# A change to a kernel

A Trainium2 kernel in Tile. Each change is traced through the code before it is run; then its result is given, and at the end why.

## The inputs

From the reference program:

~~~python
D_MODEL = 2048
BATCH = 1
SEQ = 256
DEPTH = 1
GRID_W = 64
CTX_LEN = 256
NORM_EPS = 1e-6
RW_HEADS = 16
RW_HEAD_DIM = 64
RW_WIDTH = RW_HEADS * RW_HEAD_DIM
RW_DECAY_RANK = 96
RW_ICLR_RANK = 96
RW_GATE_RANK = 64
RW_GN_EPS = 64e-5
RW_COLS = 3 * RW_WIDTH + 2 * RW_DECAY_RANK + 2 * RW_ICLR_RANK + RW_GATE_RANK
RW_SPLITS = (RW_WIDTH, 2 * RW_WIDTH, 3 * RW_WIDTH, 3 * RW_WIDTH + 2 * RW_DECAY_RANK,
             3 * RW_WIDTH + 2 * RW_DECAY_RANK + 2 * RW_ICLR_RANK)
GDN_HEADS = 8
GDN_HEAD_DIM = 128
GDN_WIDTH = GDN_HEADS * GDN_HEAD_DIM
GDN_CONV = 5
GDN_CHUNK = 64
GDN_CONV_COLS = 3 * GDN_WIDTH
GDN_AB_COLS = 4 * GDN_HEADS
GATE_COLS = 2 * D_MODEL
IN_SPLITS = (RW_COLS, RW_COLS + GDN_CONV_COLS, RW_COLS + GDN_CONV_COLS + GDN_WIDTH,
             RW_COLS + GDN_CONV_COLS + GDN_WIDTH + GDN_AB_COLS)
N_IN = IN_SPLITS[-1] + GATE_COLS
FFN_HIDDEN = -(-8 * D_MODEL // (3 * 256)) * 256
kernel_name = 'hybrid_rwkv7_gdn_dit_block'
~~~

The reference program's inputs, by name, type and shape:

~~~text
x: float32 [1, 256, 2048]
c: float32 [1, 2048]
ctx: float32 [1, 256, 2048]
c_ctx: float32 [2048]
w_ada: float32 [1, 2048, 12288]
b_ada: float32 [1, 12288]
norm1_w: float32 [1, 2048]
w_in: float32 [1, 2048, 11744]
rw_mu: float32 [1, 3520]
rw_w0: float32 [1, 2, 1024]
rw_w2: float32 [1, 2, 96, 1024]
rw_a0: float32 [1, 2, 1024]
rw_a2: float32 [1, 2, 96, 1024]
rw_g2: float32 [1, 64, 1024]
rw_k_k: float32 [1, 1024]
rw_k_a: float32 [1, 1024]
rw_r_k: float32 [1, 16, 64]
rw_ln_w: float32 [1, 1024]
rw_ln_b: float32 [1, 1024]
gdn_conv_w: float32 [1, 5, 3072]
gdn_a_log: float32 [1, 2, 8]
gdn_dt_bias: float32 [1, 2, 8]
gdn_norm_w: float32 [1, 128]
merge_p_a: float32 [1, 1024, 2048]
merge_p_b: float32 [1, 1024, 2048]
w_out: float32 [1, 2048, 2048]
norm2_w: float32 [1, 2048]
ffn_w_gate_up: float32 [1, 2048, 11264]
ffn_w_down: float32 [1, 5632, 2048]
final_norm_w: float32 [2048]
~~~

## The kernel

This version passes the check below. Parts that the changes do not touch are left out, as marked.

~~~python
import itertools
from contextlib import ExitStack
import numpy as np
import concourse.bacc as bacc
import concourse.bass as bass
import concourse.tile as tile
from concourse import mybir
from concourse.bass_utils import run_bass_kernel_spmd
F32 = mybir.dt.float32
F32R = mybir.dt.float32r
AF = mybir.ActivationFunctionType
ALU = mybir.AluOpType
PSUM = bass.MemoryType.PSUM
DRAM = bass.MemoryType.DRAM
P = 128
D = 2048
KT = D // P
T = 256
HID = 5632
NH = HID // P
NPAIR = 8
NGH = 8
DECAY = 0.6065306597126334
GATES_A, GATES_B = ((6, 3, 0, 2, 3, 3, 1, 3), (3, 0, 0, 0, 0, 2, 6, 8))
LAT = dict(dma=2.4, hop=0.3, own=0.1, grp=32, crank=-1, cg=4, turn=0.13)
LNEXP = "natural_log_exp_and_others"
SIGM = "sigmoid_and_others"
UNIT = 64 * 64 + 64
_C = {}
# ... lines 30 to 35 left out
NC_COLS = _n
_P = {}
# ... lines 38 to 43 left out
NP_COLS = _n
def const_array():
    c = np.zeros((P, NC_COLS), np.float32)
    def put(name, a):
        lo, hi = _C[name]
        c[:, lo:hi] = np.asarray(a, np.float32).reshape(P, hi - lo)
# ... lines 50 to 57 left out
    same = (i % 16)[:, None] == np.arange(16)[None]
# ... lines 59 to 68 left out
class Places:
    def __init__(self, pool, arena, *tags):
        self.pool, self.slots, at = pool, {}, 0
        for tag, n, bufs in tags:
            self.slots[tag] = itertools.cycle([arena[:, at + n * i:at + n * i + n] for i in range(bufs)])
            at += n * bufs
    def tile(self, shape, dtype, tag=None, name=None, bufs=1):
        tag = tag or name
        if tag not in self.slots:
            return self.pool.tile(shape, dtype, tag=tag, name=name, bufs=bufs)
        t = next(self.slots[tag])[:, :int(np.prod(shape[1:]))]
        ax = "abcd"[:len(shape) - 1]
        return t.rearrange(f"p ({' '.join(ax)}) -> p {' '.join(ax)}", **dict(zip(ax, shape[1:])))
HOP = LAT['hop']
class Op:
    def __init__(self, lane, cost, call, kind=None):
        self.lane, self.cost, self.call, self.kind = lane, cost, call, kind
class Lane:
    def __init__(self, engine, fixed, each, own, psum=0.0):
        self.engine, self.fixed, self.each, self.own, self.psum = engine, fixed, each, own, psum
    def __getattr__(self, name):
        def op(out, *a, **k):
            if name == "preload_act_table_set":
                return Op(self, 1.3, lambda: self.engine.preload_act_table_set(out))
            if name == "dma_start":
                return Op(self, 0.6 if self.each > 0.002 else 0.33, lambda: self.engine.dma_start(out, *a))
            n = int(np.prod(out.shape[1:]))
            kind = "full"
            if name == "transpose" and len(a) == 2:
                cost = 0.109
            elif name == "matmul":
                rows, m = a[0].shape[0], out.shape[0]
                if a[0].dtype == F32R:
                    cost, kind = 0.0035 + 0.000448 * n, "split"
                elif rows <= 64 and m <= 64:
                    cost, kind = 0.026 if rows < 64 else max(0.06, 0.05 + 0.00015 * n), (rows, m)
                elif m <= 64:
                    cost, kind = 0.085 if m == 64 else 0.12, (rows, m)
                else:
                    cost = (0.0054 + 0.00167 * n) * (1.22 if rows == 96 else 1)
            else:
                psum = a and getattr(a[0], "tensor", None) is not None and "PSum" in type(a[0].tensor).__name__
                cost = (self.psum if psum else self.fixed) + self.each * n
                if name == "tensor_tensor_scan":
                    cost *= 1.9
                elif name == "scalar_tensor_tensor" and not psum:
                    cost *= 1.2
            return Op(self, cost, lambda: getattr(self.engine, name)(out, *a, **k), kind)
        return op
class Loads:
    def __init__(self, queue):
        self.queue, self.free = queue, 0.0
    def __call__(self, out, src, slow=1.0):
        self.queue.dma_start(out, src)
        cost = int(np.prod(out.shape)) * 4 / 360e3 * slow
        self.free = max(self.free, weave.now) + cost
        return self.free + LAT["dma"] - weave.now
class Issued(Loads):
    def __call__(self, out, src, slow=1.0):
        yield self.queue.dma_start(out, src)
        cost = int(np.prod(out.shape)) * 4 / 360e3 * slow
        self.free = max(self.free, weave.now) + cost
        return self.free + LAT["dma"] - weave.now
class Banks:
    def __init__(self, pool, tag, n):
        self.pool, self.tag, self.free = pool, tag, [0.0] * n
    def tile(self):
        return self.pool.tile([P, 512], F32, tag=self.tag, name=self.tag)
class Weave:
    def __init__(self):
        self.work, self.free, self.done, self.now, self.kind = [], {}, {}, 0.0, "split"
    def add(self, rank, gen, at=None):
        now = self.now
        w = [rank, gen, None, now if at is None else at, None, None]
        self.work.append(w)
        self.step(w, None)
        self.now = now
# ... lines 146 to 160 left out
    def there(self, w):
        x = w[5]
        if isinstance(x, tuple) and isinstance(x[0], Banks):
            return len(x[0].free) >= len(x)
        return bool(x.free) if isinstance(x, Banks) else x in self.done
    def take(self, w):
        x = w[5]
        w[5] = None
        if isinstance(x, tuple) and isinstance(x[0], Banks):
            w[3] = max([w[3]] + [b.free.pop(0) for b in x])
            return [b.tile() for b in x]
        if isinstance(x, Banks):
            w[3] = max(w[3], x.free.pop(0))
            return x.tile()
        w[3] = max(w[3], self.done[x] + HOP)
    def ready(self, *name):
        self.done[name] = self.now
    def release(self, banks):
        banks.free.append(self.now)
# ... lines 180 to 220 left out
def emit(ctx: ExitStack, tc, A, out, dbg=None):
    nc = tc.nc
    V, S, G, Q = nc.vector, nc.scalar, nc.gpsimd, nc.sync
    E = nc.tensor
    global weave
    weave = Weave()
    dq = Loads(Q)
    e, v, s = Lane(E, 0.0, 0.0, 0.0), Lane(V, 0.07, 0.00104, LAT["own"], 0.13), Lane(S, 0.09, 0.00086, LAT["own"], 0.165)
    g = Lane(G, 0.06, 0.0024, LAT["own"])
    aq = Issued(s)
    ent = ctx.enter_context
    cst = ent(tc.tile_pool(name="cst", bufs=1))
    wp = ent(tc.tile_pool(name="wp", bufs=2))
    pmm = ent(tc.tile_pool(name="pmm", bufs=3, space=PSUM))
    pa = ent(tc.tile_pool(name="pa", bufs=2, space=PSUM))
    pi = ent(tc.tile_pool(name="pi", bufs=1, space=PSUM))
    psq = ent(tc.tile_pool(name="psq", bufs=2, space=PSUM))
    dpool = ent(tc.tile_pool(name="dpool", bufs=1, space=DRAM))
    C = cst.tile([P, NC_COLS], F32, name="C")
    Q.dma_start(C, A["consts"])
    PR = cst.tile([P, NP_COLS], F32, name="PR")
    Q.dma_start(PR, A["prm"])
    def c_(name):
        return C[:, _C[name][0]:_C[name][1]]
    def p_(name, i=None, rows=P):
        lo, hi = _P[name]
        if i is None:
            return PR[:rows, lo:hi]
        return PR[:rows, lo + i:lo + i + 1]
# ... lines 250 to 256 left out
    mmb, pab, pib, psb = Banks(pmm, "mm", 3), Banks(pa, "pa", 2), Banks(pi, "pi", 1), Banks(psq, "s", 2)
    def pst(pool, tag, shape=None):
        return pool.tile([P, 512], F32, tag=tag, name=tag)
    mod = cst.tile([P, 96], F32, name="mod")
    NMU = 29
    om = cst.tile([P, NMU], F32, name="om")
    mq = cst.tile([P, NMU, 4], F32, name="mq")
    mc = cst.tile([P, NMU, 2], F32, name="mc")
# ... lines 265 to 270 left out
    omka = cst.tile([P, 8], F32, name="omka")
    V.tensor_scalar(omka, p_("ka"), -1.0, 1.0, ALU.mult, ALU.add)
    scanm = cst.tile([P, 512], mybir.dt.bfloat16, name="scanm")
    V.memset(scanm, 1.0)
    zero = cst.tile([P, 130], F32, name="zero")
# ... lines 276 to 279 left out
    def load_w(src, M, nk, kchunk=8, ks=0, into=None):
# ... lines 281 to 283 left out
        for k0, k1 in zip([ks] + ends, ends):
            n = k1 - k0
            if into is None:
                raw = wpool[0].tile([P, 8, P], F32, tag="wraw", name="wraw", bufs=wbufs[0])
                hi = wpool[0].tile([P, 8, P], F32R, tag="whi", name="whi", bufs=wbufs[1])
                lo = wpool[0].tile([P, 8, P], F32R, tag="wlo", name="wlo", bufs=wbufs[2])
            else:
                raw = into[2].tile([P, 8, P], F32, tag="wr", name="wr")
# ... lines 292 to 302 left out
    def gemm(ps, wt, X, n, first=True, last=True):
        Xh, Xl = X
        for i, (k, hi, lo) in enumerate(wt):
            E.matmul(ps, hi, Xh[:, k, :n], start=first and i == 0, stop=False)
            E.matmul(ps, hi, Xl[:, k, :n], start=False, stop=False)
            E.matmul(ps, lo, Xh[:, k, :n], start=False, stop=last and i == len(wt) - 1)
    def split(hi, lo, src):
        S.copy(hi, src)
        V.tensor_sub(lo, src, hi.bitcast(F32))
    hx_ctx = ExitStack()
    hx = hx_ctx.enter_context(tc.tile_pool(name="hx", bufs=1, side="right"))
    H2 = (hx.tile([P, KT, 2, T], F32R, name="hxh"), hx.tile([P, KT, 2, T], F32R, name="hxl"))
    HX = tuple(t.rearrange("p k a t -> p k (a t)") for t in H2)
    def rms_scale(pool, parts, n, name):
        ps = pst(pa, "pa")
        for i, sq in enumerate(parts):
            E.matmul(ps[:, :n], ones, sq, start=i == 0, stop=i == len(parts) - 1)
        r = pool.tile([P, n], F32, tag=name, name=name)
        S.activation(r, ps[:, :n], AF.Ln, bias=eps, scale=1.0 / D)
        S.activation(r, r, AF.Exp, scale=-0.5)
        return r
    def square_sum(pool, src, acc, first):
        sq = pool.tile([P, T], F32, tag="sq", name="sq", bufs=3)
        S.activation(acc if first else sq, src, AF.Square)
        return sq
    ck = cst.tile([P, KT, 2], F32, name="ck")
    Q.dma_start(ck, A["ck"])
    S.activation(ck, ck, AF.Silu)
    scr = [dpool.tile([2 * 8 * 2 * UNIT], F32, name=f"scr{i}") for i in range(2)]
    tscr = [dpool.tile([2 * 8 * 2 * UNIT], F32, name=f"tscr{i}") for i in range(2)]
    NE = 8
    with tc.tile_pool(name="p0", bufs=1) as p0, \
            tc.manual_schedule(engines={mybir.EngineType.PE, mybir.EngineType.DVE, mybir.EngineType.Activation,
                                        mybir.EngineType.SP}):
        modc = p0.tile([P, 32], F32, name="modc")
        xt = p0.tile([P, KT, T], F32, name="xt")
        ct = p0.tile([P, KT, T], F32, name="ct")
        ckr = p0.tile([P, KT, 2, 16], F32, name="ckr")
        low = [pst(pi, "pi"), pst(pmm, "mm"), pst(psq, "s"), pst(psq, "s"), pst(pmm, "mm"), pst(pa, "pa")]
        LOWS = ((0, P, 512), (P, P, 512), (2 * P, P, 512), (3 * P, 96, 512), (480, P, 512), (608, P, T))
        NL = 736
        aws, lws = {}, {}
        def load_ada(e, c):
            w = aws[e, c] = p0.tile([P, 4, 4, P], F32, tag="aw", name="aw", bufs=6)
            Q.dma_start(w, A["ada_first"][e, :, 4 * c:4 * c + 4])
        def load_low(e):
            lws[e] = [wp.tile([P, 8, P], F32, tag="wraw", name="wraw", bufs=3).rearrange("p k m -> p (k m)")[:, :NL]
                      for _ in range(2)]
            for k in range(2):
                Q.dma_start(lws[e][k], A["w_low"][e, :, k])
# ... lines 353 to 359 left out
        ps = pst(pa, "pa")
        for k in range(KT):
            sq = p0.tile([P, 2, T], F32, tag="sq", name="sq", bufs=2)
# ... lines 363 to 365 left out
        rs = p0.tile([P, 2, T], F32, name="rs")
        S.preload_act_table_set(LNEXP)
        S.activation(rs.rearrange("p a t -> p (a t)"), ps, AF.Ln, bias=eps, scale=1.0 / D)
        S.activation(rs, rs, AF.Exp, scale=-0.5)
        s1 = p0.tile([P, 2, 16], F32, name="s1")
        def ada_part(ps, e, c):
            for i in range(4):
                k = 4 * c + i
                for g in range(4):
                    E.matmul(ps[32 * g:32 * g + 32, 0:P], ckr[:, k].rearrange("p a b -> p (a b)"), aws[e, c][:, i, g],
                             start=k == 0, stop=k == KT - 1)
        def rows_of(e, ps, between):
            rows = p0.tile([P, 2, T], F32, tag="sq", name="rows", bufs=2)[:, 0, 0:P]
# ... lines 379 to 396 left out
        def low_split(e):
            res = []
            for k in range(2):
                pool = p0 if e % 2 else wp
                hi, lo = (pool.tile([P, 8, P] if pool is wp else [P, NL], F32R, tag=f"{t}{k}" if pool is p0 else t, name=t,
                                    bufs=1 if pool is p0 else 2) for t in ("whi", "wlo"))
                if pool is wp:
                    hi, lo = (t.rearrange("p k m -> p (k m)")[:, :NL] for t in (hi, lo))
                S.copy(hi, lws[e][k])
                V.tensor_sub(lo, lws[e][k], hi.bitcast(F32))
                res.append((hi, lo))
            return res
        def low_products(e, w):
            for ps, (o, m, n) in zip(low, LOWS):
                for k in range(2):
                    gemm(ps[:m, :n], [(2 * e + k, w[k][0][:, o:o + m], w[k][1][:, o:o + m])], HX, n,
                         e == 0 and k == 0, e == NE - 1 and k == 1)
                yield
        before = None
# ... lines 416 to 435 left out
        for t in tscr:
            Q.dma_start(t.rearrange("(p a n) -> p a n", p=P, a=8), zero.unsqueeze(1).to_broadcast([P, 8, 130]))
    def shift(ps, M, j, dst, ctx_part=True):
        n = 512 if ctx_part else T
        yield s.activation(dst[:M, :n], ps[:M, :n], AF.Identity, scale=om[:M, j:j + 1])
        pg = ps[:M, 0:T].rearrange("p (r w) -> p r w", w=64)
        dg = dst[:M, 0:T].rearrange("p (r w) -> p r w", w=64)
        def add(o, i, sc):
            return v.scalar_tensor_tensor(o, i, sc, o, ALU.mult, ALU.add)
# ... lines 445 to 448 left out
        if ctx_part:
            yield add(dst[:M, T + 1:512], ps[:M, T:511], mc[:M, j, 0:1])
            yield add(dst[:M, T:511], ps[:M, T + 1:512], mc[:M, j, 1:2])
    def blocks(t, n):
        a = t[0:16]
        return bass.AP(a.tensor, a.offset, [[1040, n], [64, 16], [1, 16]])
    def unit_rows(t, h, u0, nu):
        a = t[0:16]
        return bass.AP(a.tensor, a.offset + (2 * u0 + h) * UNIT, [[64, 64], [2 * UNIT, nu], [1, 64]])
    def invert(pool, Lt, parts, nu, which, full, fill):
        h2 = nu // 2
        late = 0.0 if nu == 16 else 1.2
        sl, tl = scr[which], tscr[which]
        T0 = pool.tile([P, nu, 64], F32, tag="iv0", name="T0")
        Tx = pool.tile([P, nu, 64], F32, tag="ivx", name="Tx", bufs=2)
        us = (slice(0, h2), slice(h2, nu))
        flip = T0[:, us[0]]
        for h in range(2):
            r = slice(64 * h, 64 * h + 64)
            for u0, ap in parts(h, 0):
                yield v.transpose(flip[r, u0:u0 + ap.shape[1], :], ap)
            w = yield from aq(unit_rows(sl, h, 0, h2), flip[r], 2)
            for u0, ap in parts(h, 1):
                w = yield from aq(unit_rows(sl, h, h2 + u0, ap.shape[1]), ap, 2)
        yield w + late
        nb = nu * 8
        xt = pool.tile([P, 512], F32, tag="XT", name="XT")
        X, TT = (xt[:, i:i + 256].rearrange("p (a b) -> p a b", a=16) for i in (0, 256))
        w = yield from aq(X[:nb], blocks(sl, nb), 2)
        yield fill.memset(TT, 0.0)
        yield fill.memset(xt[:, 256::17], 1.0)
        yield w + late
        prod = pool.tile([P, 64], F32, tag="prod", name="prod")
        for j in range(15):
            n, m = 15 - j, j + 1
            pr = prod[:nb, :n * m].rearrange("p (i c) -> p i c", c=m)
            yield v.tensor_mul(pr, X[:nb, j + 1:, j:j + 1].to_broadcast([nb, n, m]),
                               TT[:nb, j:j + 1, :m].to_broadcast([nb, n, m]))
            yield v.tensor_add(TT[:nb, j + 1:, :m], TT[:nb, j + 1:, :m], pr)
        yield (yield from aq(blocks(tl, nb), TT[:nb], 2))
        for h in range(2):
            r = slice(64 * h, 64 * h + 64)
            yield from aq(T0[r, us[0]], unit_rows(tl, h, 0, h2), 2)
            w = yield from aq(Tx[r, us[1]], unit_rows(tl, h, h2, h2), 2)
        yield w + late
        yield v.transpose(Tx[:, us[0]], T0[:, us[0]])
        yield v.transpose(T0[:, us[1]], Tx[:, us[1]])
        def N_(h, u):
            return T0[64 * h:64 * h + 64, u, :]
        def Nt_(h, u):
            return Tx[64 * h:64 * h + 64, u, :]
        fours = [(h, u, 32 * b, slice(64 * h + 32 * b, 64 * h + 32 * b + 32)) for u in range(nu) for h in range(2) for b in range(2)]
        Qm = xt[:, :16 * nu].rearrange("p (u c) -> p u c", c=16)
        ps = yield pib
        pv = ps[:, 0:32 * nu].rearrange("p (k u c) -> p k u c", k=2, c=16)
        yield [e.matmul(pv[r, 0, u], Lt(h, u)[b:b + 32, b:b + 32], T0[r, u, b + 16 * (u // h2):b + 16 * (u // h2) + 16],
# ... lines 505 to 514 left out
        quads = []
# ... lines 516 to 521 left out
        def out(t, d, h, ps, low):
            rows = slice(64 * h + 32 * d, 64 * h + 32 * d + 32) if low else slice(64 * h + 32 - 32 * d, 64 * h + 64 - 32 * d)
            cols = slice(32 - 32 * d, 64 - 32 * d) if low else slice(32 * d, 32 * d + 32)
            return (s.copy if h else v.tensor_copy)(t[rows, us[d], cols],
                                                    ps[rows, 0:32 * h2].rearrange("p (i c) -> p i c", c=32))
        ps = yield pib
        yield [e.matmul(ps[dst, 32 * i:32 * i + 32], Lt(h, u)[cs, cd], T0[src, u, cs], start=True, stop=True)
               for i, h, u, src, dst, cs, cd in quads]
        qo = pool.tile([P, h2, 32], F32, tag="ivo", name="qo")
        yield v.tensor_copy(qo, ps[:, 0:32 * h2].rearrange("p (i c) -> p i c", c=32))
        yield [e.matmul(ps[src, 32 * i:32 * i + 32], qo[dst, i, :], Tx[dst, u, cd], start=True, stop=True)
               for i, h, u, src, dst, cs, cd in quads]
        for h in range(2):
            yield [out(Tx, d, h, ps, True) for d in range(2)]
        weave.release(pib)
        if full:
            ps = yield pib
            yield [e.matmul(ps[dst, 32 * i:32 * i + 32], Tx[dst, u, cd], qo[dst, i, :], start=True, stop=True)
                   for i, h, u, src, dst, cs, cd in quads]
            for h in range(2):
                yield [out(T0, d, h, ps, False) for d in range(2)]
            weave.release(pib)
        return N_, Nt_, Tx
    oad = dpool.tile([8, P, T], F32, name="oad")
    abd = dpool.tile([4, 32, P], F32, name="abd")
    gtok = cst.tile([P, 4, 16], F32, name="gtok")
    btok = cst.tile([P, 4, 16], F32, name="btok")
    egc = cst.tile([P, 4, 16], F32, name="egc")
    eta = cst.tile([P, 4, 16], F32, name="eta")
    egl = cst.tile([P, 4, 16], F32, name="egl")
    sgd_ = dpool.tile([8, P, 4, 512], F32, name="sgd_")
    arp = ent(tc.tile_pool(name="arp", bufs=1))
    arena = arp.tile([P, 9544], F32, name="arena")
# ... lines 555 to 558 left out
    rs = rk_ctx.enter_context(tc.tile_pool(name="rs", bufs=1, reuse_waits="tile"))
    def c3(t):
        return t.rearrange("p (c t) -> p c t", t=64)
    rpool = rs
    rs = Places(rs, arena, *rplaces)
    half = (slice(0, 64), slice(64, 128))
    pr = [{} for _ in range(NPAIR)]
    def turn(src, g0, ng, put):
        ps = yield pab
        yield [e.transpose(ps[:, P * g:P * g + P], src[:, P * (g0 + g):P * (g0 + g) + P], ident) for g in range(ng)]
        for j in range(2):
            yield [put(j, i, ps[half[i], 0:P * ng].rearrange("p (g k) -> p g k", k=P)[:, :, 64 * j:64 * j + 64])
                   for i in range(2)]
        weave.release(pab)
# ... lines 573 to 575 left out
    sgd = rs.tile([64, T], F32, tag="sgd", name="sgd")
    def lowrank_out(p, j, ps, so):
        yield s.activation(so, ps, AF.Sigmoid, bias=p_("w0" if j < 2 else "a0", 8 * (j % 2) + p))
        weave.release(psb)
        yield s.dma_start(sgd_[p, :, j], so)
        yield 2.5
        if j == 3:
            weave.ready("lowrank", p)
    def lowrank():
        yield s.preload_act_table_set(SIGM)
        lin = rs.tile([P, 2, 8, 2, 64], F32, tag="KB", name="lin", bufs=2).rearrange("p a b c d -> p (a b c d)")[:96].rearrange("p (j t) -> p j t", j=4)
        raw = rs.tile([P, 4, 64], F32, tag="Y", name="raw").rearrange("p a b -> p (a b)")[:64]
        ab = rs.tile([P, 512], F32, tag="XT", name="ab")[:32]
# ... lines 589 to 598 left out
        out = [rs.tile([P, 8, 2, 64], F32, tag=f"VX{i}", name="lo").rearrange("p a b c -> p (a b c)") for i in range(2)]
        out = [t[:, n:n + 512] for t in out for n in (0, 512)]
        for p in range(NPAIR):
# ... lines 602 to 606 left out
            if p % 2 == 0:
                w = wp.tile([P, 8, P], F32, tag="wraw", name="wraw", bufs=3)
# ... lines 609 to 613 left out
    def prepare(p):
# ... lines 615 to 617 left out
        k = rs.tile([P, 512], F32, tag="k", name="k")
# ... lines 619 to 622 left out
        r = rs.tile([P, T], F32, tag="r", name="r")
# ... lines 624 to 629 left out
        kk = rs.tile([P, 512], F32, tag="kkn", name="kkn")
        yield s.activation(kk, k, AF.Square, scale=p_("kk", p))
        ps = yield pab
        yield e.matmul(ps, bd64, kk, start=True, stop=True)
        inv = rs.tile([P, 512], F32, tag="t1", name="inv")
        yield s.activation(inv, ps, AF.Ln, bias=eps)
        weave.release(pab)
        yield s.activation(inv, inv, AF.Exp, scale=-0.5)
        yield v.scalar_tensor_tensor(kk, k, p_("kk", p), inv, ALU.mult, ALU.mult)
        for d in range(2):
            if p:
                yield "grams", p - 1, d
            sg = rs.tile([P, 512], F32, tag="sg", name="sg")
            dq(sg, sgd_[p, :, d, :])
            ic = rs.tile([P, 512], F32, tag="ic", name="ic", bufs=2)
            yield dq(ic, sgd_[p, :, 2 + d, :])
            cs = sg
            ei = rs.tile([P, 8, 65], F32, tag="ei", name="ei")
# ... lines 648 to 656 left out
            en = rs.tile([P, 512], F32, tag="t1", name="en")
            yield s.activation(en, cs, AF.Exp, scale=DECAY)
            if not d:
# ... lines 660 to 663 left out
                o["et"] = et = rs.tile([P, 16], F32, tag="et", name="et", bufs=3)
                o["LT"] = rs.tile([P, 2, 8, 64], F32, tag="LT", name="LT", bufs=2)
            yield v.tensor_copy(et[:, 8 * d:8 * d + 8].unsqueeze(2), end)
            la = o["la", d] = rs.tile([P, 4, 2, P], F32, tag=f"LAl{d}", name="LAl", bufs=3)
            lc = o["lc", d] = rs.tile([P, 4, 2, 64], F32, tag=f"LAc{d}", name="LAc", bufs=3)
# ... lines 669 to 672 left out
            kd = rs.tile([P, 512], F32, tag=f"kd{d}", name="kd")
            yield v.tensor_scalar(kd, ic, p_("ka", p), omka[:, p:p + 1], ALU.mult, ALU.add)
            yield v.tensor_mul(kd, kd, k)
            if d == 0:
                if p > 2:
                    yield "out", p - 3
                o["kb"] = kb = rs.tile([P, T], F32, tag="bon", name="bon", bufs=3)
# ... lines 680 to 691 left out
    def grams(p, d):
        o = pr[p]
        yield "prepared", p, d
        LT, la, lc, ic, kt = o["LT"], o["la", d], o["lc", d], o["ic", d], o["kt", d]
        def m4(a, b, rows):
            return rmask[rows, d, a:b].unsqueeze(1).to_broadcast([64 if rows != slice(0, P) else P, 4, b - a])
        p1, p2 = yield pab, pab
# ... lines 699 to 707 left out
        p1, p2 = yield pab, pab
        yield [e.matmul(ps[h if src is ic else half[1 - j], P * c:P * c + P], src[h, 64 * c:64 * c + 64], la[h, c, j, :],
                             start=True, stop=True) for c in range(4) for ps, src in ((p1, ic), (p2, kt)) for j, h in enumerate(half)]
        pv = p1.rearrange("p (c t) -> p c t", t=P)
# ... lines 712 to 718 left out
        if d == 0:
            o["Pm"] = rs.tile([P, 2, 4, 64], F32, tag="Pm", name="Pm", bufs=3)
        yield v.tensor_mul(o["Pm"][:, d], pv[:, :, 64:P], m4(64, P, slice(0, P)))
        weave.release(pab)
        if d == 0:
            if p > 1:
                yield "scan", p - 2
            o["KB"] = rs.tile([P, 2, 8, 2, 64], F32, tag="KB", name="KB", bufs=2)
        else:
            yield "grams", p, 0
        KB = o["KB"]
        yield from turn(ic, 0, 4, lambda j, i, w: s.copy(KB[half[j], d, i::2, j, :], w))
        yield from turn(kt, 0, 4, lambda j, i, w: s.copy(KB[half[1 - j], d, i::2, j, :], w))
        weave.ready("grams", p, d)
    def inverse(p):
        o = pr[p]
        for d in range(2):
            yield "LT", p, d
        if p:
            yield "inverse", p - 1
        LT = o["LT"]
        _, o["Tt"], _ = yield from invert(rs, lambda h, u: LT[64 * h:64 * h + 64, u // 8, u % 8, :],
                                          lambda h, d: [(0, LT[64 * h:64 * h + 64, d])], 16, p % 2, False, g)
        weave.ready("inverse", p)
    def values(p):
        o = pr[p]
        yield "vgemm", p
        o["v"] = val = rs.tile([P, 512], F32, tag="v", name="v")
        yield from shift(o["vps"], P, 16 + p, val)
        weave.release(mmb)
        yield "keys", p
        bon = o["kb"]
        ps = yield pab
        yield e.matmul(ps[:, :T], bd64, bon, start=True, stop=True)
        yield v.scalar_tensor_tensor(bon, ps[:, :T], 0.5, val[:, 0:T], ALU.mult, ALU.mult)
        weave.release(pab)
        weave.ready("values", p)
    def scan(p):
# ... lines 757 to 760 left out
        VX = []
        for i, g0 in enumerate((2, 0)):
            vx = rs.tile([P, 8, 2, 64], F32, tag=f"VX{i}", name="VX")
            yield from turn(o["v"], g0, 2, lambda j, i, w: s.copy(
                vx.rearrange("p (d c) s k -> p d c s k", d=2)[half[1 - j], :, i::2, j, :],
                w.unsqueeze(1).to_broadcast([64, 2, 2, 64])))
            VX.append(vx)
        weave.ready("turned", p)
        yield "inverse", p
        for d in range(2):
            yield "grams", p, d
        LAl, LAc, KB, Pm, Tt, et = [o["la", d] for d in range(2)], [o["lc", d] for d in range(2)], o["KB"], o["Pm"], o["Tt"], o["et"]
        Y = rs.tile([P, 4, 64], F32, tag="Y", name="Y")
        for n in range(8):
            m = n % 4
            vx, la = (VX[0], LAc) if n < 4 else (VX[1], LAl)
            cm = (m, 3 - m)
            cs_ = tuple(c + 4 * (n < 4) for c in cm)
            both = slice(m, 8 - m, 7 - 2 * m)
            dh = [(d, j, h) for d in range(2) for j, h in enumerate(half)]
            ps = yield psb
            ops = []
            for d, j, h in dh:
                w = slice(0, P) if n else half[1 - j]
                ops.append(e.matmul(ps[h, 64 * d:64 * d + 64], la[d][w, cm[d], j, 0:64], vx[w, 4 * d + cm[d], j, :],
                                    start=True, stop=True))
            yield ops
            R1 = rs.tile([P, 2, 64], F32, tag="R1", name="R1")
            yield s.copy(R1.rearrange("p d t -> p (d t)"), ps[:, 0:P])
            yield [e.matmul(ps[h, P + 64 * d:P + 64 * d + 64], Tt(j, 8 * d + cs_[d]), R1[h, d, :], start=True, stop=True)
                   for d, j, h in dh]
            acc = yield psb
            ops = []
            if 0 < n < 7:
                for j, h in enumerate(half):
                    ops.append(e.matmul(c3(acc[h, 0:P]), ident[h, h], vx[h, both, j, :], start=True, stop=False))
            if n >= 4:
                for d, j, h in dh:
                    ops.append(e.matmul(acc[h, P + 64 * d:P + 64 * d + 64], vx[:, 4 * d + cm[d], j, :],
                                        la[d][:, cm[d], j, 64:P], start=n == 7 and d == 0, stop=False))
            if ops:
                yield ops
            for j, h in enumerate(half):
                yield s.copy(vx[h, both, j, :], c3(ps[h, P:2 * P]))
            weave.release(psb)
            ops = []
            if n < 7:
                for d, j, h in dh:
                    ops.append(e.matmul(acc[h, 64 * d:64 * d + 64], KB[:, d, cs_[d], j, :], vx[:, 4 * d + cm[d], j, :],
                                        start=n == 0 and d == 0, stop=n < 4 and d == 1))
            if n >= 4:
                for d, j, h in dh:
                    ops.append(e.matmul(acc[h, P + 64 * d:P + 64 * d + 64], vx[h, 4 * d + cm[d], j, :], Pm[h, d, cm[d], :],
                                        start=False, stop=d == 1))
            yield ops
            if n < 7:
# ... lines 817 to 831 left out
        g2 = rs.tile([P, P], F32, tag="gate", name="g2")[:64]
        Q.dma_start(g2, A["g2"][:, P * p:P * p + P])
        ps = yield pab
        yield e.matmul(ps[:, T:], g2, sgd, start=True, stop=True)
        gate = rs.tile([P, T], F32, tag="y3", name="gate")
# ... lines 837 to 839 left out
        y2 = rs.tile([P, T], F32, tag="y2", name="y2")
# ... lines 841 to 844 left out
        yield s.activation(y2, y2, AF.Exp, scale=-0.5)
# ... lines 846 to 853 left out
    gts_ = dpool.tile([40, P, T], F32, name="gts_")
    gate_next = iter(range(40))
    def gate_out(pool, j, ps):
        g = pool.tile([P, T], F32, tag="gt", name="gt")
        yield s.copy(g, ps[:, :T])
        weave.release(mmb)
        Q.dma_start(gts_[j], g)
    def cast(src, i):
        raws = []
        for c in range(2):
            raw = wp.tile([P, 8, P], F32, tag="wraw", name="wraw", bufs=3)
            raws.append((raw, weave.now + dq(raw, src[:, 8 * c:8 * c + 8, :])))
        for c, (raw, at) in enumerate(raws):
# ... lines 867 to 869 left out
            hi, lo = (wp.tile([P, 8, P], F32R, tag=t, name=t) for t in ("whi", "wlo"))
# ... lines 871 to 891 left out
        def choose():
            for i, (what, p, need) in enumerate(todo):
                if need is None or weave.done.get(need, 1e9) <= weave.now:
                    return todo.pop(i)[:2]
        def source(what, p):
            return A["w128"][48 + p if what == "g" else 3 * p + "kvr".index(what) if what in "kvr" else 24 + 3 * p + "KVQ".index(what)]
# ... lines 898 to 937 left out
    class Shared:
        def __init__(self):
            self.arena = Places(None, arena, *gplaces)
        def tile(self, shape, dtype, tag=None, name=None, bufs=1):
            tag = tag or name
            if tag not in shared:
                return self.arena.tile(shape, dtype, tag=tag, name=name)
            own, n, bufs = shared[tag]
            t = rpool.tile(first[own], F32, tag=own, name=name, bufs=bufs)
            if len(first[own]) > 2:
                ax = "abcd"[:len(first[own]) - 1]
                t = t.rearrange(f"p {' '.join(ax)} -> p ({' '.join(ax)})")
            ax = "abcd"[:len(shape) - 1]
            t = t[:, :int(np.prod(shape[1:]))]
            return t.rearrange(f"p ({' '.join(ax)}) -> p {' '.join(ax)}", **dict(zip(ax, shape[1:])))
    gs = Shared()
    hd = [{} for _ in range(NGH)]
    nbtok = cst.tile([P, 4, 16], F32, name="nbtok")
    al = cst.tile([P, 1], F32, name="al")
    ob = gs.tile([P, 8, T], F32, name="ob")
    gorder = ([2, 3, 0, 1], [3, 2, 1, 0])
    TF = []
    def begin():
# ... lines 961 to 963 left out
        l2s = gs.tile([P, 512], F32, tag="l2s", name="sc")
        sp, bet, t0, t1 = (l2s[:, i:i + P] for i in range(0, 512, P))
        t2 = gs.tile([P, 512], F32, tag="gm", name="t2")[:, 0:P]
        yield dq(sp, abd.rearrange("b r t -> (b r) t"))
        yield s.activation(bet, sp, AF.Sigmoid)
        yield s.activation(sp, sp, AF.Identity, bias=p_("dtb"))
        yield s.preload_act_table_set(LNEXP)
        yield s.activation(t0, sp, AF.Abs)
        yield s.activation(t0, t0, AF.Exp, scale=-1.0)
# ... lines 973 to 984 left out
        ps = yield pab
# ... lines 986 to 1003 left out
        for i in range(2):
            tf = gs.tile([P, 8, P], F32, name=f"TF{i}")
            yield g.memset(tf, 0.0)
            TF.append(tf)
        weave.ready("places")
    def conv(ps, j, dst, n):
        w = lambda t: p_("conv", 5 * j + t)
        yield s.activation(dst[:, 0:T * n], ps[:, 0:T * n], AF.Identity, scale=w(2))
        pv = ps[:, 0:T * n].rearrange("p (s t) -> p s t", s=n)
# ... lines 1013 to 1021 left out
    def l2n(t, n, scale=1.0):
        sq = gs.tile([P, 512], F32, tag="l2s", name="l2s")
        yield s.activation(sq[:, :n], t[:, :n], AF.Square)
        ps = yield pab
        yield e.matmul(ps[:, :n], ones, sq[:, :n], start=True, stop=True)
        yield s.activation(sq[:, :n], ps[:, :n], AF.Ln, bias=eps)
        weave.release(pab)
        yield s.activation(sq[:, :n], sq[:, :n], AF.Exp, scale=-0.5)
        yield v.scalar_tensor_tensor(t[:, :n], t[:, :n], scale, sq[:, :n], ALU.mult, ALU.mult)
    def features(h):
# ... lines 1032 to 1038 left out
        kvq = gs.tile([P, 1280], F32, tag="kvq", name="kvq")
# ... lines 1040 to 1048 left out
    def tokens(h):
# ... lines 1050 to 1055 left out
        o["keg"] = keg = gs.tile([P, 2, 4, P], F32, tag="keg", name="keg")
        o["kta"] = kta = gs.tile([P, 2, 4, P], F32, tag="kta", name="kta")
        o["vt"] = vt = gs.tile([P, 4, P], F32, tag="vt", name="gvt")
        ps = yield pab
# ... lines 1060 to 1062 left out
        ps = yield pab
# ... lines 1064 to 1071 left out
    def decays(h):
# ... lines 1073 to 1078 left out
        for d in range(2):
            col = 8 * d + h
            gm = gs.tile([P, 4, P], F32, tag="gm", name="gm")
# ... lines 1082 to 1086 left out
            ed = gs.tile([P, 4, P], F32, tag=f"Ed{d}", name="Ed")
# ... lines 1088 to 1091 left out
            if d == 0:
# ... lines 1093 to 1096 left out
                o["Qe"] = gs.tile([P, 2, T], F32, tag="Qe", name="Qe")
            ps = yield pab
            yield e.matmul(ps[:, :T], ones, gf[:, 0:T], start=True, stop=True)
            eq = gs.tile([P, T], F32, tag="eq", name="eq")
# ... lines 1101 to 1104 left out
    def head_grams(h):
# ... lines 1106 to 1110 left out
        o["LT"] = LT = gs.tile([P, 8, P], F32, tag="LTg", name="LT")
        o["PT"] = PT = gs.tile([P, 2, 2, P], F32, tag=f"PT{h % 2}", name="PT")
# ... lines 1113 to 1126 left out
    def head_inverse(h):
# ... lines 1128 to 1134 left out
        LT = o["LT"]
# ... lines 1136 to 1145 left out
        ps = yield pib
        yield [f for b in range(4) for f in
               (e.matmul(ps[64:128, 64 * b:64 * b + 64], LT[0:64, b, 64:128], N64(0, b), start=True, stop=True),
                e.matmul(ps[0:64, 64 * b:64 * b + 64], LT[64:128, 4 + b, 0:64], N64(1, 4 + b), start=True, stop=True))]
        q3 = gs.tile([P, 4, 64], F32, tag="q3", name="q3")
        yield v.tensor_copy(q3.rearrange("p b c -> p (b c)"), ps[:, 0:T])
        yield [f for b in range(4) for f in
               (e.matmul(ps[0:64, T + 64 * b:T + 64 * b + 64], q3[64:128, b, :], T64(1, b), start=True, stop=True),
                e.matmul(ps[64:128, T + 64 * b:T + 64 * b + 64], q3[0:64, b, :], T64(0, 4 + b), start=True, stop=True))]
# ... lines 1155 to 1158 left out
    def head_scan(h):
# ... lines 1160 to 1167 left out
        NW = gs.tile([P, 2, 4, P], F32, tag="NW", name="NW")
# ... lines 1169 to 1175 left out
        O = gs.tile([P, 2, P], F32, tag="O", name="O")
        St = None
        for n in range(4):
# ... lines 1179 to 1183 left out
            Vn = gs.tile([P, 2, P], F32, tag="Vn", name="Vn")
# ... lines 1185 to 1187 left out
            if n < 3:
                ps = yield psb
                yield [e.matmul(ps[:, P * d:P * d + P], kta[:, d, bs[d], :], Vn[:, d, :], start=True, stop=True) for d in range(2)]
                Sn = gs.tile([P, 2, P], F32, tag=f"St{n % 2}", name="St")
# ... lines 1192 to 1213 left out
        y2 = gs.tile([P, T], F32, tag="gy2", name="gy2")
        yield s.activation(y2, Of, AF.Square)
        ps = yield psb
# ... lines 1217 to 1219 left out
        yield s.activation(y2, y2, AF.Exp, scale=-0.5)
# ... lines 1221 to 1225 left out
    def ada_rest():
        yield ("places",)
        yield "out", NPAIR - 1
        kb = [gs.tile([P, 2, 1024], F32, tag="aw", name="aw") for _ in range(2)]
        acc, ws = kb[0][:, 0], [kb[0][:, 1], kb[1][:, 0], kb[1][:, 1]]
        arow = gs.tile([P, T], F32, tag="arow", name="arow")
# ... lines 1232 to 1267 left out
    def merge_rows():
        for n in ("gram", "tok", "decay"):
            yield n, NGH - 1
        Q.dma_start(rows, oad.rearrange("k p t -> p k t"))
# ... lines 1272 to 1287 left out
        weave.tensor = e
# ... lines 1289 to 1293 left out
    adp = ad_ctx.enter_context(tc.tile_pool(name="adp", bufs=1, reuse_waits="tile"))
    def scale2():
        for b in (4, 5):
            acc = adp.tile([P, 1024], F32, tag="acc", name="acc")
            for k in range(KT):
                w = adp.tile([P, 1024], F32, tag="aw", name="aw", bufs=3)
# ... lines 1300 to 1304 left out
                if k == KT - 1:
# ... lines 1306 to 1308 left out
                    arow = adp.tile([P, T], F32, tag="arow", name="arow")
# ... lines 1310 to 1318 left out
    gp = gates_ctx.enter_context(tc.tile_pool(name="gp", bufs=1, reuse_waits="tile", side="right"))
    PA = gp.tile([P, KT, T], F32, name="PA")
    Oa = (gp.tile([P, 8, T], F32R, name="oah"), gp.tile([P, 8, T], F32R, name="oal"))
    for i in range(8):
        split(Oa[0][:, i, :], Oa[1][:, i, :], rows[:, i, :])
    gts = gp.tile([P, 32, T], F32, name="gts")
# ... lines 1325 to 1327 left out
        ps = pst(pmm, "mm")
# ... lines 1329 to 1335 left out
    x1 = x1p.tile([P, KT, T], F32, name="x1")
    ssum = x1p.tile([P, T], F32, name="ssum")
# ... lines 1338 to 1341 left out
    mp = m_ctx.enter_context(tc.tile_pool(name="mp", bufs=1, reuse_waits="tile"))
    M = (mp.tile([P, KT, T], F32R, name="mh"), mp.tile([P, KT, T], F32R, name="ml"))
    for j in range(KT):
        ps = pst(pmm, "mm")
        gemm(ps[:, 0:T], load_w(A["pb"][j], P, 8), Oa, T)
        G.tensor_mul(PA[:, j], PA[:, j], gts[:, j])
        m = x1p.tile([P, T], F32, tag="m", name="m")
# ... lines 1349 to 1354 left out
    zap = ent(tc.tile_pool(name="zap", bufs=1, reuse_waits="tile", side="right"))
    W4 = zap.tile([P, 2, 4, KT, P], F32R, tag="za", name="w4")
# ... lines 1357 to 1359 left out
        ps = pst(pmm, "mm")
# ... lines 1361 to 1365 left out
        for _ in itertools.islice(scale_next, 1):
# ... lines 1367 to 1372 left out
    with tc.tile_pool(name="fp", bufs=1, reuse_waits="tile") as fp:
        Hf = (fp.tile([P, KT, T], F32R, name="hfh"), fp.tile([P, KT, T], F32R, name="hfl"))
        s2 = x1p.tile([P, 16], F32, name="s2")
        V.scalar_tensor_tensor(s2, mod[:, 64:80], 1.0, p_("n2"), ALU.add, ALU.mult)
        for k in range(KT):
            hb = x1p.tile([P, T], F32, tag="hb", name="hb")
# ... lines 1379 to 1387 left out
        Z = (zap.tile([P, 2, 32, T], F32R, tag="za", name="za"), fp.tile([P, 2, NH - 32, T], F32R, name="zb"))
        cb = x1p.tile([P, 4, 512], F32, name="cb")
        Q.dma_start(cb, A["cvec"].partition_broadcast(P).rearrange("p (a d) -> p a d", a=4))
        graw = x1p.tile([P, 16, 4], F32, name="graw")
        for j in range(NH):
# ... lines 1393 to 1398 left out
            g = fp.tile([P, T], F32, tag="g", name="g", bufs=2)
# ... lines 1400 to 1404 left out
            if 2 <= j < 34:
                for a in range(2):
                    c = (j - 2) // 2
                    i = 2 * (j % 2) + a
                    w = fp.tile([P, 512], F32, tag="aw", name="aw", bufs=3)
# ... lines 1410 to 1431 left out
def layouts(x, c, ctx, c_ctx, w_ada, b_ada, norm1_w, w_in, rw_mu, rw_w0, rw_w2, rw_a0, rw_a2,
# ... lines 1433 to 1436 left out
    def tok(a):
        return np.ascontiguousarray(np.asarray(a, f).T.reshape(KT, P, T).transpose(1, 0, 2))
    def cols(w, idx, m=P):
        w = np.asarray(w, f)
        K = w.shape[0]
        out = np.empty((len(idx), P, K // P, m), f)
        for i, s in enumerate(idx):
            out[i] = w[:, s:s + m].reshape(K // P, P, m).transpose(1, 0, 2)
        return out
    def pp(a):
        return np.asarray(a, f).reshape(-1, P).T
    A = {}
    A["consts"] = const_array()
    prm = np.zeros((P, NP_COLS), f)
    def put(name, a):
        lo, hi = _P[name]
        a = np.asarray(a, f)
        prm[:a.shape[0], lo:hi] = a
# ... lines 1455 to 1471 left out
    for name, a in (("alog", gdn_a_log), ("dtb", gdn_dt_bias)):
        put(name, np.tile(np.pad(np.asarray(a[0], f).reshape(16, 1), ((0, 16), (0, 0))), (4, 1)))
# ... lines 1474 to 1507 left out
def kernel(**inputs):
    arrays = layouts(**{k: np.asarray(v) for k, v in inputs.items()})
    nc = bacc.Bacc("TRN2", target_bir_lowering=False, num_devices=1, dynamic_dma_scratch_size=1024)
    A = {k: nc.dram_tensor(k, a.shape, F32, kind="ExternalInput").ap() for k, a in arrays.items()}
    out = nc.dram_tensor("out", (P, KT, T), F32, kind="ExternalOutput").ap()
    with tile.TileContext(nc, schedule_with_timeline_sim=True) as tc, ExitStack() as ctx:
        emit(ctx, tc, A, out)
    r = run_bass_kernel_spmd(nc, [arrays], core_ids=[0])
    o = r.results[0]["out"]
    return np.ascontiguousarray(o.transpose(1, 0, 2).reshape(D, T).T).reshape(1, T, D)
~~~

## The check

Each version is built for the chip and then run in the instruction-level simulator with its race detector on. The run must end, and the outputs must be finite and agree with the reference within bounds. A version can fail by a data race, a semaphore race, a deadlock, NaN or inf, wrong values, a read of memory that it has not written, or a refusal by the build. The simulator fills memory that was never written with NaN and refuses most reads of bytes that still belong to an earlier tile. Tile gives a tile its slot at its first write; tiles of one tag take their slots in the order in which the code first writes them, while other ready work may be reordered; a deadlock over slots is found when the kernel is built.

## Change 1, to the kernel above

~~~diff
--- before.py
+++ after.py
@@ -91,7 +91,7 @@
             if name == "preload_act_table_set":
                 return Op(self, 1.3, lambda: self.engine.preload_act_table_set(out))
             if name == "dma_start":
-                return Op(self, 0.6 if self.each > 0.002 else 0.33, lambda: self.engine.dma_start(out, *a))
+                return Op(self, 0.6 if self.each > 0.002 else 0.06, lambda: self.engine.dma_start(out, *a))
             n = int(np.prod(out.shape[1:]))
             kind = "full"
             if name == "transpose" and len(a) == 2:
@@ -120,12 +120,6 @@
         self.queue, self.free = queue, 0.0
     def __call__(self, out, src, slow=1.0):
         self.queue.dma_start(out, src)
-        cost = int(np.prod(out.shape)) * 4 / 360e3 * slow
-        self.free = max(self.free, weave.now) + cost
-        return self.free + LAT["dma"] - weave.now
-class Issued(Loads):
-    def __call__(self, out, src, slow=1.0):
-        yield self.queue.dma_start(out, src)
         cost = int(np.prod(out.shape)) * 4 / 360e3 * slow
         self.free = max(self.free, weave.now) + cost
         return self.free + LAT["dma"] - weave.now
@@ -227,7 +221,6 @@
     dq = Loads(Q)
     e, v, s = Lane(E, 0.0, 0.0, 0.0), Lane(V, 0.07, 0.00104, LAT["own"], 0.13), Lane(S, 0.09, 0.00086, LAT["own"], 0.165)
     g = Lane(G, 0.06, 0.0024, LAT["own"])
-    aq = Issued(s)
     ent = ctx.enter_context
     cst = ent(tc.tile_pool(name="cst", bufs=1))
     wp = ent(tc.tile_pool(name="wp", bufs=2))
@@ -467,14 +460,14 @@
             r = slice(64 * h, 64 * h + 64)
             for u0, ap in parts(h, 0):
                 yield v.transpose(flip[r, u0:u0 + ap.shape[1], :], ap)
-            w = yield from aq(unit_rows(sl, h, 0, h2), flip[r], 2)
+            w = dq(unit_rows(sl, h, 0, h2), flip[r], 2)
             for u0, ap in parts(h, 1):
-                w = yield from aq(unit_rows(sl, h, h2 + u0, ap.shape[1]), ap, 2)
+                w = dq(unit_rows(sl, h, h2 + u0, ap.shape[1]), ap, 2)
         yield w + late
         nb = nu * 8
         xt = pool.tile([P, 512], F32, tag="XT", name="XT")
         X, TT = (xt[:, i:i + 256].rearrange("p (a b) -> p a b", a=16) for i in (0, 256))
-        w = yield from aq(X[:nb], blocks(sl, nb), 2)
+        w = dq(X[:nb], blocks(sl, nb), 2)
         yield fill.memset(TT, 0.0)
         yield fill.memset(xt[:, 256::17], 1.0)
         yield w + late
@@ -485,11 +478,11 @@
             yield v.tensor_mul(pr, X[:nb, j + 1:, j:j + 1].to_broadcast([nb, n, m]),
                                TT[:nb, j:j + 1, :m].to_broadcast([nb, n, m]))
             yield v.tensor_add(TT[:nb, j + 1:, :m], TT[:nb, j + 1:, :m], pr)
-        yield (yield from aq(blocks(tl, nb), TT[:nb], 2))
+        yield dq(blocks(tl, nb), TT[:nb], 2)
         for h in range(2):
             r = slice(64 * h, 64 * h + 64)
-            yield from aq(T0[r, us[0]], unit_rows(tl, h, 0, h2), 2)
-            w = yield from aq(Tx[r, us[1]], unit_rows(tl, h, h2, h2), 2)
+            dq(T0[r, us[0]], unit_rows(tl, h, 0, h2), 2)
+            w = dq(Tx[r, us[1]], unit_rows(tl, h, h2, h2), 2)
         yield w + late
         yield v.transpose(Tx[:, us[0]], T0[:, us[0]])
         yield v.transpose(T0[:, us[1]], Tx[:, us[1]])
@@ -529,18 +522,18 @@
                for i, h, u, src, dst, cs, cd in quads]
         qo = pool.tile([P, h2, 32], F32, tag="ivo", name="qo")
         yield v.tensor_copy(qo, ps[:, 0:32 * h2].rearrange("p (i c) -> p i c", c=32))
-        yield [e.matmul(ps[src, 32 * i:32 * i + 32], qo[dst, i, :], Tx[dst, u, cd], start=True, stop=True)
+        if full:
+            yield [e.matmul(ps[src, 32 * i:32 * i + 32], qo[dst, i, :], Tx[dst, u, cd], start=True, stop=True)
+                   for i, h, u, src, dst, cs, cd in quads]
+            for h in range(2):
+                yield [out(Tx, d, h, ps, True) for d in range(2)]
+            weave.release(pib)
+            ps = yield pib
+        yield [e.matmul(ps[dst, 32 * i:32 * i + 32], Tx[dst, u, cd], qo[dst, i, :], start=True, stop=True)
                for i, h, u, src, dst, cs, cd in quads]
         for h in range(2):
-            yield [out(Tx, d, h, ps, True) for d in range(2)]
+            yield [out(T0, d, h, ps, False) for d in range(2)]
         weave.release(pib)
-        if full:
-            ps = yield pib
-            yield [e.matmul(ps[dst, 32 * i:32 * i + 32], Tx[dst, u, cd], qo[dst, i, :], start=True, stop=True)
-                   for i, h, u, src, dst, cs, cd in quads]
-            for h in range(2):
-                yield [out(T0, d, h, ps, False) for d in range(2)]
-            weave.release(pib)
         return N_, Nt_, Tx
     oad = dpool.tile([8, P, T], F32, name="oad")
     abd = dpool.tile([4, 32, P], F32, name="abd")
@@ -737,8 +730,28 @@
         if p:
             yield "inverse", p - 1
         LT = o["LT"]
-        _, o["Tt"], _ = yield from invert(rs, lambda h, u: LT[64 * h:64 * h + 64, u // 8, u % 8, :],
-                                          lambda h, d: [(0, LT[64 * h:64 * h + 64, d])], 16, p % 2, False, g)
+        N, _, _ = yield from invert(rs, lambda h, u: LT[64 * h:64 * h + 64, u // 8, u % 8, :],
+                                    lambda h, d: [(0, LT[64 * h:64 * h + 64, d])], 16, p % 2, False, g)
+        for d in range(2):
+            yield "grams", p, d
+        KB, Pm = o["KB"], o["Pm"]
+        p0, p1 = yield pab, pab
+        pm = yield pib
+        ops = []
+        pairs = [(d, c) for d in range(2) for c in range(8)]
+        for i, (d, c) in enumerate(pairs):
+            ops += [e.matmul((p0, p1)[d][half[1 - j], 64 * c:64 * c + 64], N(j, 8 * d + c), KB[half[j], d, c, j, :],
+                             start=True, stop=True) for j in range(2)]
+            if i % 2:
+                dm, m = divmod(i // 2, 4)
+                ops += [e.matmul(pm[half[j], T * dm + 64 * m:T * dm + 64 * m + 64], N(j, 8 * dm + m), Pm[half[j], dm, m, :],
+                                 start=True, stop=True) for j in range(2)]
+        yield ops
+        for d, ps in enumerate((p0, p1)):
+            yield [s.copy(KB[half[j], d, :, j, :], c3(ps[half[1 - j]])) for j in range(2)]
+            weave.release(pab)
+        yield v.tensor_copy(Pm.rearrange("p d c k -> p (d c k)"), pm)
+        weave.release(pib)
         weave.ready("inverse", p)
     def values(p):
         o = pr[p]
@@ -769,7 +782,7 @@
         yield "inverse", p
         for d in range(2):
             yield "grams", p, d
-        LAl, LAc, KB, Pm, Tt, et = [o["la", d] for d in range(2)], [o["lc", d] for d in range(2)], o["KB"], o["Pm"], o["Tt"], o["et"]
+        LAl, LAc, KB, Pm, et = [o["la", d] for d in range(2)], [o["lc", d] for d in range(2)], o["KB"], o["Pm"], o["et"]
         Y = rs.tile([P, 4, 64], F32, tag="Y", name="Y")
         for n in range(8):
             m = n % 4
@@ -785,10 +798,6 @@
                 ops.append(e.matmul(ps[h, 64 * d:64 * d + 64], la[d][w, cm[d], j, 0:64], vx[w, 4 * d + cm[d], j, :],
                                     start=True, stop=True))
             yield ops
-            R1 = rs.tile([P, 2, 64], F32, tag="R1", name="R1")
-            yield s.copy(R1.rearrange("p d t -> p (d t)"), ps[:, 0:P])
-            yield [e.matmul(ps[h, P + 64 * d:P + 64 * d + 64], Tt(j, 8 * d + cs_[d]), R1[h, d, :], start=True, stop=True)
-                   for d, j, h in dh]
             acc = yield psb
             ops = []
             if 0 < n < 7:
@@ -801,7 +810,7 @@
             if ops:
                 yield ops
             for j, h in enumerate(half):
-                yield s.copy(vx[h, both, j, :], c3(ps[h, P:2 * P]))
+                yield s.copy(vx[h, both, j, :], c3(ps[h, 0:P]))
             weave.release(psb)
             ops = []
             if n < 7:
~~~

### Trace

1. Hunks in order.
- `Lane`: the cost estimate of `dma_start` goes from 0.33 to 0.06; emission order only.
- `Issued` and `aq` are removed.
- `invert`: seven DMA lines move from the ScalarE lane to `dq` (SyncE), touching `scr`, `tscr`, T0, X, TT, Tx.
- `invert` tail: for `full=False` the last merge now fills T0 (N_) instead of Tx (Nt_); for `full=True` the sequence is unchanged.
- `inverse`: takes two `pab` banks and `pib`, multiplies N by KB and Pm, rewrites KB and Pm in place.
- `scan`: drops Tt, R1 and the Tt matmul; `vx` is copied from `ps[h, 0:P]`.

2. DMA queue move. Both SP and ACT issue HWDGE copies, and no cast is involved (all F32). Does `dq(X[:nb], blocks(sl, nb))` see the writes to `sl`? Queue order does not give this; the Trainium skill, "DMA: Bandwidth & Descriptors", states that DMAs on one queue are not ordered. `sl` and `tl` are pool tiles of `dpool`, so Tile draws the read-after-write edges from the access patterns, which are unaltered. Emission order: `dq` emits at the call, and the preceding `yield v.transpose` has already been emitted when the generator resumes. `yield dq(blocks(tl, nb), ...)` comes after the last `tensor_add`. The data edges of the moved DMAs point only to earlier-emitted work, so a cycle from this move is unlikely.

3. `invert` tail with `full=False`. `ps` is taken once, the quads write `ps[dst, 32i:32i+32]`, `v.tensor_copy(qo, ...)` reads it, then the new matmul rewrites `ps[dst, ...]` with `start=True`. It reads `qo`, so it follows the copy. `out(T0, d, h, ps, False)` reads rows `64h+32-32d`, then one release: one take, one release. With `full=True`: two takes, two releases. The Tx operand `Tx[dst, u, cd]` is a diagonal block, which the skipped `out(Tx, ..., True)` did not write (rows `32d`, cols `32-32d` are off-diagonal). The result `Tx^T qo` is the transpose of the old `qo^T Tx`, so T0 holds Tx transposed. The definition of `quads` is left out.

4. Algebra. Old: the vx slot held `Tt^T R1`, and later `KB^T (Tt^T R1) = (Tt KB)^T R1`. New: `matmul(lhsT=N, rhs=KB)` gives `N^T KB = Tt KB`. The state product matches. KB's b part sits at `KB[half[j], d, c, j]` (from `turn(ic, ...)`), the rows that meet the `vx[h, ..., j]` slot. The k part at `half[1-j]` is untouched.

5. Chunk indices. In scan the old operand was `Tt(j, 8*d + cs_[d])` with `cs_ = c + 4*(n<4)`. n=0: cs=(4,7); n=4: cs=(0,3); n=7: cs=(3,0). `KB[:, d, cs_[d], j]` uses the same chunk, and the new `N(j, 8*d+c)` with `KB[..., d, c, j]` matches for c=0..7. For Pm, n≥4, so cs=cm in 0..3: `vx^T Pm` old `(Tt^T R1)^T Pm = R1^T (Tt Pm)`; new Pm is `N^T Pm` with `N(j, 8*dm+m)`. Loop: i=1 gives (0,0), i=9 gives (1,0), i=15 gives (1,3); columns `256*dm+64*m`, 0 to 512, one bank, both halves written. `Pm` flattened `(d c k)` is 512 in the same order.

6. Does another reader use the vx slot as the solved value? The identity matmul `ident[h,h], vx[h, both, j]` is emitted before the copy and reads the state stored there, as before. The `la[...64:P]` product also precedes the copy. Lines 817 to 831 are left out.

7. Is KB fully written before the new read? `turn(ic, 0, 4, ...)`: four groups, `i::2` gives chunks 0..7 for both j. `inverse` waits on `"grams", p, d` for both d, set after both turns. Pm is written before that too. `scan` waits on `"inverse", p` before reading either. Each is transformed once per pair.

8. Row tiles and banks in the new matmuls. The Trainium skill, "PSUM — Partial Sum Buffer", says different row tiles cannot access the same bank at once and software must synchronise them, with the error measured for one bank × quadrant. For KB: j=0 is row tile 0 (partitions 0–63) writing partitions 64–127; j=1 is row tile 64 writing partitions 0–63. Within `p0` or `p1` every write to quadrants 2,3 comes from row tile 0 and every write to quadrants 0,1 from row tile 64. For `pm`: j=0 row tile 0 writes quadrants 0,1; j=1 row tile 64 writes quadrants 2,3. No quadrant of a bank receives two row tiles. `lhsT` and `rhs` start on the same partition (64j). All groups are single matmuls with `start=True, stop=True`; clearing bits leaves data intact.

9. Evacuation. `s.copy(KB[half[j], d, :, j, :], c3(ps[half[1-j]]))`: shapes [64, 8, 64] on both sides, a 64-partition shift on ScalarE, of the form already in `turn` (`ps[half[i]]` to `KB[half[j]]`). Only ScalarE reads p0, p1; only VectorE reads `pm`, a separate tile and so a separate bank. The in-place writes follow the matmul reads by Tile's write-after-read edges.

10. scan's `ps`. With R1 gone, ScalarE copies `c3(ps[h, 0:P])`, shape [64, 2, 64], into `vx[h, both, j, :]`; `both` at m=0 is (0,7), at m=3 is (3,4), two chunks. All four dh matmuls write those columns. The removed block held an edge from the first matmuls to ScalarE; the copy now carries the same edge on `ps`. The copy overwrites vx bytes that the first matmuls and the acc matmuls read; same tile, tracked.

11. Deadlock. `inverse` holds both `pab` while waiting for `pib` (one bank). Does any holder of `pib` wait for `pab`? In the printed `invert`, between take and release of `pib` there are only matmuls and copies. `inverse(p)` releases `pib` inside `invert` before the grams wait, and takes `pab` only after grams are done. `head_inverse` takes `pib` and shows no `pab` request; part of it is left out. Chain: `grams(p)` needs `"scan", p-2`, which needs `inverse(p-2)`; no cycle.

12. Lifetime of T0. Tag `iv0` has bufs=1 and is now read until the end of `inverse(p)`. `inverse(p+1)` allocates T0 only after `"inverse", p`, set after those reads. If `iv0` is an arena place, Tile tracks it as part of `arena`, with emission order correct. Whether the first `head_inverse` shares `iv0` and waits for `inverse(7)` is in left-out lines. Tx lives shorter than before, and R1 frees space.

13. Weighing. No printed line gives a certain fault. Open risks: changed emission order from the cheaper DMA cost exposing a slot reuse in unseen code, the longer life of T0 against the GDN inversion, and a detector that treats the row-tile writes per bank rather than per quadrant. The riskiest new access is the paired matmul into `(p0, p1)[d][half[1 - j], ...]`, closed by that `half[1 - j]` index, which keeps each row tile in its own quadrants. The forecast is a pass.

Verdict before the run: it passes the check (chance of passing: 77 in 100).

### Result

The version passed the check.

## Why change 1 passed

A near version failed with a data race:

~~~text
PsumBankConflict: PSUM bank conflict (core 0): PE WRITE(pa_2618) and the earlier PE WRITE(pa_2618) both use PSUM bank 3, partitions 64-95, and nothing orders them: the earlier instruction is PE instruction #1574 and engine PE is only synchronized with PE instructions through #1558. PSUM collision: two Tensor Engine matmuls from different row tiles (stationary operands at SBUF partitions 64 and 0, tiling mode 64x64) write the same PSUM bank quadrant (partitions 64-127 and 64-127) without ordering. The PE array runs different row tiles of one tiling mode concurrently; on trn2 this is NRT error 1004 (PSUM_COLLISION) at 4 or more fp32 columns per matmul and silently wrong sums at 1-2 columns.
[cut]
~~~

From that version to this one:

~~~diff
--- before.py
+++ after.py
@@ -739,22 +739,15 @@
         pm = yield pib
         ops = []
-        for d, ps in enumerate((p0, p1)):
-            same = [(c, j) for c in (0, 4) for j in range(2)]
-            cross = [(c, j) for c in (1, 2, 3, 5, 6, 7) for j in range(2)]
-            near = [e.matmul(ps[half[j], 64 * c:64 * c + 64], N(j, 8 * d + c), KB[half[j], d, c, j, :], start=True, stop=True)
-                    for c, j in same]
-            near += [e.matmul(pm[half[j], T * d + 64 * c:T * d + 64 * c + 64], N(j, 8 * d + c), Pm[half[j], d, c, :],
-                              start=True, stop=True) for c in range(4) for j in range(2)]
-            far = [e.matmul(ps[half[1 - j], 64 * c:64 * c + 64], N(j, 8 * d + c), KB[half[j], d, c, j, :], start=True, stop=True)
-                   for c, j in cross]
-            for i in range(0, 12, 2):
-                ops += near[i:i + 2] + far[i:i + 2]
+        pairs = [(d, c) for d in range(2) for c in range(8)]
+        for i, (d, c) in enumerate(pairs):
+            ops += [e.matmul((p0, p1)[d][half[1 - j], 64 * c:64 * c + 64], N(j, 8 * d + c), KB[half[j], d, c, j, :],
+                             start=True, stop=True) for j in range(2)]
+            if i % 2:
+                dm, m = divmod(i // 2, 4)
+                ops += [e.matmul(pm[half[j], T * dm + 64 * m:T * dm + 64 * m + 64], N(j, 8 * dm + m), Pm[half[j], dm, m, :],
+                                 start=True, stop=True) for j in range(2)]
         yield ops
         for d, ps in enumerate((p0, p1)):
-            pv = c3(ps)
-            yield [f for j in range(2) for f in
-                   (s.copy(KB[half[j], d, 0::4, j, :], pv[half[j], 0::4]),
-                    s.copy(KB[half[j], d, :, j, :].rearrange("p (a b) k -> p a b k", b=4)[:, :, 1:],
-                           pv[half[1 - j]].rearrange("p (a b) k -> p a b k", b=4)[:, :, 1:]))]
+            yield [s.copy(KB[half[j], d, :, j, :], c3(ps[half[1 - j]])) for j in range(2)]
             weave.release(pab)
         yield v.tensor_copy(Pm.rearrange("p d c k -> p (d c k)"), pm)
~~~

The change holds because each PSUM quadrant of p0 and p1 is written from one PE row tile only. The deciding line is `(p0, p1)[d][half[1 - j], 64 * c:64 * c + 64]`. For all 8 chunks, j=0 (stationary operand at partition 0) writes partitions 64-127, and j=1 (partition 64) writes partitions 0-63. In `pm`, `half[j]` is likewise used throughout.

The rule comes from the message and from the Trainium skill, "PSUM — Partial Sum Buffer": different row tiles of one tiling mode run concurrently, so two of them writing one bank quadrant without ordering collide, even on disjoint columns.

The near version mixed both placements in one bank. Its `same` chunks 0 and 4 wrote `ps[half[j]]`, and its `cross` chunks wrote `ps[half[1 - j]]`. In the first group of `ops`, `near` (c=0, j=1) writes partitions 64-127 from partition 64, and the next matmul, `far` (c=1, j=0), writes partitions 64-127 from partition 0. This matches the message: `pa_2618`, stationary operands at partitions 64 and 0, both outputs on partitions 64-127. It is likely the reported pair, though the message does not name the chunk. Every instruction sat in a single `yield ops`, with nothing but queue order between them.

Neither version was run on a chip; the pass settles the simulator check only.

The trace in hindsight. Step 8 decided it, and step 13 named the right closing index. Step 1 miscounts: six DMA lines of `invert` move from `aq` to `dq`, not seven; the count did not affect the result. The result settles step 13's doubts for the simulator: the detector judges row-tile writes per quadrant, since two row tiles sharing p0 in different quadrants passed while a shared quadrant failed. The longer life of T0 and the changed emission order caused no fault in this run. Steps 3 (`quads`), 6 (the end of `scan`), 11 and 12 (`head_inverse`, the placement of `iv0`) rested on left-out lines. Step 2 assumed that Tile tracks the hand-built DRAM patterns, which the run bears out.

To carry over. When a change adds 64x64 matmuls from both partition halves into one PSUM tile, list for each bank quadrant the start partition of every stationary operand that writes it. Two different starts among its 64x64 matmuls need an ordering, other quadrants or separate tiles, even on disjoint columns.
